# A change to a kernel

A Trainium2 kernel in raw Bass. Each change is traced through the code before it is run; then its result is given, and at the end why.

## The inputs

From the reference program:

~~~python
D_MODEL = 1024
BATCH = 1
SEQ = 256
DEPTH = 1
D_FF = 2816
PLE_DIM = 256
HG_HEADS = 4
HG_KDIM = 128
HG_VDIM = 128
HG_FDIM = HG_HEADS * HG_KDIM
HG_WIDTH = HG_HEADS * HG_VDIM
CHUNK = 64
MLA_HEADS = 4
Q_LORA = 256
KV_LORA = 128
NOPE_DIM = 128
ROPE_DIM = 64
V_DIM = 128
QK_DIM = NOPE_DIM + ROPE_DIM
MLA_WIDTH = MLA_HEADS * V_DIM
QBLOCK = 128
ROPE_THETA = 10000.0
MIX_WIDTH = HG_WIDTH + MLA_WIDTH
IN_SIZES = (HG_FDIM, HG_FDIM, HG_WIDTH, HG_WIDTH, Q_LORA, KV_LORA, ROPE_DIM)
IN_WIDTH = sum(IN_SIZES)
EPS = 1e-6
POOL_GROUPS = 4
POOL_WINDOWS = (2, 4, 8, 16)
POOL_GROUP_W = 128
POOL_W = POOL_GROUPS * POOL_GROUP_W
POOL_OUT_GROUP_W = D_MODEL // POOL_GROUPS
ATTN_HEADS = 16
HEAD_DIM = 64
ATTN_W = ATTN_HEADS * HEAD_DIM
Q_BLOCK = 128
N_BRANCH = 2
IN_W = POOL_W + 3 * ATTN_W + ATTN_HEADS + N_BRANCH * D_MODEL
PEER_HEADS = 8
N_KEYS = 128
N_EXPERTS = N_KEYS * N_KEYS
PEER_HALF = 128
PEER_KEY_DIM = 2 * PEER_HALF
PEER_TOPK = 16
TOK_CHUNK = 128
N_MOD = 6
def setup_inputs(seed=0):
    out = dict(first_inputs(seed))
    for name, value in second_inputs(seed + 1).items():
        if name != "x":
            out[name + "_2"] = value
    return out
def setup_inputs(seed=0):
    import zlib
    import numpy as np
    out = dict(_drawn_inputs(seed))
    spreads = {}
    factors = {'ln_ffn1': 4.16,
     'ln_mix': 2.889,
     'hg_out_norm': 4.942,
     'q_a_norm': 8.0,
     'kv_a_norm': 7.815,
     'ln_ffn2': 5.098,
     'ln_ple': 64.0,
     'norm1_g_2': 4.739,
     'pool_scale_2': 6.008,
     'norm2_g_2': 31.832,
     'final_g_2': 7.905}
    for name, (base, spread) in spreads.items():
        noise = np.random.default_rng([zlib.crc32(name.encode()), seed]).standard_normal(out[name].shape)
        drawn = base * np.exp(spread * noise) if base else spread * noise
        out[name] = __import__('jax').numpy.asarray(drawn.astype(out[name].dtype))
    for name, factor in factors.items():
        out[name] = (out[name] * factor).astype(out[name].dtype)
    return out
~~~

## The kernel

This version passes the check below. Parts that the changes do not touch are left out, as marked.

~~~python
from contextlib import ExitStack
import numpy as np
import concourse.bass as bass
from concourse import mybir
P = 128
T = 256
TB = T // P
D = 1024
C = D // P
FF = 2816
FC = FF // P
FB = FF // T
HH = 4
ROPE = 64
QK = 128 + ROPE
AH = 16
AD = 64
PH = 8
NK = 128
TK = 16
EPS = 1e-6
# ... lines 22 to 26 left out
MODS = 6 * D // T
# ... lines 28 to 32 left out
GROUPS = TK // GROUP
FEW = 4
DIAGS = 8
UNITS = PH * TB
# ... lines 37 to 57 left out
S_END = S_PQ + PH
# ... lines 59 to 77 left out
def pick_groups(j):
    sizes = [GROUP] * GROUPS if j < UNITS - 1 else [GROUP, 2, 2, 2, 2, 1, 1, 1, 1]
    return [(q, sum(sizes[:q]), size) for q, size in enumerate(sizes)]
def tensor_order():
    def weighs(first, upto):
        return [("weigh", g) for g in range(first, upto)]
    def queries(first, upto):
        return [("query", hd) for hd in range(first, upto)]
    return (queries(0, 4) + weighs(0, 8) + queries(4, 5) + weighs(8, 12) + queries(5, 6) + weighs(12, 16)
            + queries(6, 7) + weighs(16, 24) + queries(7, 8) + weighs(24, UNITS * TK))
def query_home(hd):
    return 6 + hd if hd < RAW else hd - RAW
def row_homes():
    homes = [(buffer, None) for buffer in range(PH, SLOTS)]
    for step, n in tensor_order():
        homes.append((query_home(n), ("queried", n + 2)) if step == "query" else (homes[n][0], ("weighed", n + 1)))
# ... lines 94 to 99 stand in the diff
    return f"landed_rows{buffer}", 16 * sum(b == buffer for b, _ in HOMES[:g + 1])
def columns(widths):
    at, out = 0, {}
    for name, width in widths:
        out[name] = (at, at + width)
        at += width
    return out, at
VEC, N_VEC = columns([("ffn1", C), ("mix", C), ("ffn2", C), ("ple", C), ("final1", C), ("norm1", C),
                      ("norm2", C), ("pool_scale", C), ("hg_norm", HH), ("q_a", 2), ("kv_a", 1),
                      ("lb", 2 * HH), ("c", C), ("b_mod", 6 * C), ("b_f", 1)])
CON, N_CON = columns([("ident", P), ("swap", ROPE), ("causal", 2 * P), ("iota", TK), ("inv_freq", 1),
                      ("is_value", 1), ("not_value", 1), ("sel_q", AH), ("sel_k", AH)])
SMALL, N_SMALL = columns([("w_q_up", 2 * HH * QK), ("w_kv_up", HH * 2 * P), ("w_ple", 2 * D),
                          ("w_pool", 4 * T)])
class Chain:
# ... lines 115 to 122 left out
    def apart(self):
        self.eng.sem_inc(self.waited, 1)
# ... lines 125 to 129 left out
def program(nc, a, out):
    with ExitStack() as ctx:
        sems = {}
        def S(name):
            if name not in sems:
                sems[name] = ctx.enter_context(nc.semaphore(name))
            return sems[name]
        def sb(name, shape, dt=F32):
            return ctx.enter_context(nc.sbuf_tensor(name, shape, dt))
        ps = ctx.enter_context(nc.psum_tensor("ps", [P, 8, 512], F32))
# ... lines 140 to 143 left out
        keys = sb("keys", [P, 2 * PH, P])
        with nc.sbuf_tensor("rows_l", [P, 2 * D], F32) as rows_l:
# ... lines 146 to 150 left out
        ones = sb("ones", [P, P])
        zeros = sb("zeros", [P, P])
# ... lines 153 to 157 left out
        lb = sb("lb", [P, 8, HH])
        sin = sb("sin", [ROPE, T])
        with nc.sbuf_tensor("rows_s", [P, 2 * D], F32) as rows_s:
# ... lines 161 to 165 left out
        rinv = sb("rinv", [P, 2 * TB])
        with nc.sbuf_tensor("rows_w", [P, 4, 2 * D], F32) as rows_w:
# ... lines 168 to 170 left out
        with nc.sbuf_tensor("rows_x", [P, 2, 2 * D], F32) as rows_x:
# ... lines 172 to 190 left out
        def K(name, rows=P):
            lo, hi = CON[name]
            return con[0:rows, lo:hi]
        ident = K("ident")
# ... lines 195 to 225 left out
        at = 0
# ... lines 227 to 236 left out
        gtrow, fgrow = small[:, PH * 512:PH * 512 + D], e["qT"]
        gtb = inv_count[:, :, :].rearrange("p g t -> p (g t)").rearrange("p (c t) -> p c t", c=C)
        rows_a = heads(e["rows"], 6)
        out_rows = h[:, :, :].rearrange("p c t -> p (c t)").rearrange("p (b n) -> p b n", b=TB)
        scores = small[:, 0:PH * 512].rearrange("p (h b n) -> p h b n", h=PH, b=TB)
        squares = scores[:, 0:4, 0, :]
# ... lines 243 to 259 left out
        def expert_rows(g):
            return buffer(HOMES[g][0])
        def diagonal(g):
            home = (silu, pT)[g % DIAGS // 4][:, :, :].rearrange("p c t -> p (c t)")
            return home[:, g % 4 * P:(g % 4 + 1) * P]
        def unit(j):
            few = e["few"][:, j % FEW * 96:(j % FEW + 1) * 96]
            return {"expo": few[:, 0:16], "total": few[:, 16:17], "less": few[:, 17:18], "inv": few[:, 18:19],
# ... lines 268 to 276 left out
        def _(sp):
            def row(src, at):
                return src[at, :, :] if isinstance(at, int) else src[bass.ds(at, 1), :, :].rearrange("a p n -> p (a n)")
            def load(slot, turn=0):
                r, src = slot % RAW, row(a["w"], turn + slot)
                if slot >= RAW:
                    for t in range(2):
                        name, n = low_part(2 * (slot - RAW) + t)
                        sp.wait_ge(S(name), turn + n)
                        if not isinstance(turn, int):
                            sp.sem_inc(S("sp_waited"), 1)
                sp.dma_start(ring[:, r, :], src).then_inc(S(f"landed{r}"), 16)
            def load_mod(j, turn=0):
                r, src = j % MOD_RING, row(a["wmod"], turn + j)
                if j >= MOD_RING or not isinstance(turn, int):
                    sp.wait_ge(S("mod_summed"), turn + (j - MOD_RING + 1))
                sp.dma_start(wm[:, r, :, :].rearrange("p k n -> p (k n)"), src
                             ).then_inc(S(f"mod_landed{r}"), 16)
            def load_later(i):
                if i in (0, 2, 4):
                    at = slice(i * N_SMALL // 6, (i + 2) * N_SMALL // 6)
                    sp.dma_start(small[:, at], a["small"][:, at]).then_inc(S("small_landed"), 16)
                if i == 1:
                    sp.dma_start(lev_mask[:, :, :], a["lev_mask"]).then_inc(S("small_landed"), 16)
                if i == 3:
                    sp.dma_start(inv_count[:, :, :].rearrange("p g t -> p (g t)"),
                                 a["inv_count"].partition_broadcast(P).rearrange("p a t -> p (a t)")
                                 ).then_inc(S("small_landed"), 16)
                if i == 5:
                    sp.dma_start(wf[:, :, :], a["wf"]).then_inc(S("small_landed"), 16)
                    sp.dma_start(pT[:, :, :], a["p"]).then_inc(S("p_landed"), 16)
                if i == 6:
                    sp.dma_start(keys[:, :, :], a["keys"]).then_inc(S("small_landed"), 16)
            def swiglu(slot, mod):
# ... lines 311 to 318 left out
                with sp.Fori(1, turns) as i:
# ... lines 320 to 328 left out
            for half in range(2):
                at = slice(half * C // 2, (half + 1) * C // 2)
                sp.dma_start(h[:, at, :], a["x"][:, at, :]).then_inc(S(f"x_landed{half}"), 16)
# ... lines 332 to 336 left out
            sp.wait_ge(S("tiles_done"), tiles_after(S_OUT))
# ... lines 338 to 340 left out
            def load_query(hd):
                sp.dma_start(buffer(query_home(hd)), row(a["w"], weight_slot(S_PQ + hd))
                             ).then_inc(S(f"query_landed{hd}"), 16)
            sp.wait_ge(S("attended"), 5)
            sp.wait_ge(S("low_x"), 7 * C)
            for hd in range(RAW, 2 * RAW):
                load_query(hd)
            for hd in range(RAW):
                load(weight_slot(S_PQ + hd))
            for hd in range(2 * RAW, PH):
                load_query(hd)
# ... lines 352 to 358 stand in the diff
            mm = nc.tensor.matmul
            def bank(n, turn=0):
                if n >= BANKS:
                    pe.wait_ge(S("banks_freed"), turn + (n - BANKS + 1))
                return n % BANKS
            def split_tile(tile, turn=0):
                name, n = low_part(tile)
# ... lines 366 to 385 left out
            def tokens(n):
# ... lines 387 to 392 left out
                for b in range(TB):
                    for k in range(C):
                        cols = slice(b * P, (b + 1) * P)
# ... lines 396 to 400 left out
            def modulation(n, turn=0):
                pe.wait_ge(S("mod_summed"), turn + (n + MOD_RING))
                for j in range(2 * MOD_RING):
                    to = ps[:, 7, 2 * n + j:2 * n + j + 1] if isinstance(turn, int) else \
                        ps[:, 7, bass.ds(turn * 2 + (2 * n + j), 1)]
                    last = mm(to, mod_sum[:, j // 2, (j % 2) * P:(j % 2 + 1) * P], ones[:, 0:1], start=True, stop=True)
                last.then_inc(S("mod_read"), 1)
            def keep_busy(n, bank):
                for _ in range(n):
                    mm(ps[:, bank, 3 * P:4 * P], ones[:, :], ones[:, :], start=True, stop=True, skip_group_check=True)
            def sums_of_tokens(bank, x, c):
                if c == 0:
                    mm(ps[:, bank, 0:T], zeros[:, :], ones[:, :].unsqueeze(1).to_broadcast([P, TB, P]), start=True,
                       stop=False, skip_group_check=True)
                for b in range(TB):
                    last = mm(ps[:, bank, b * P:(b + 1) * P], x[:, c, b * P:(b + 1) * P], ones[:, :], start=False,
                              stop=(c == C - 1), skip_group_check=True)
# ... lines 418 to 425 left out
            def spread(m):
                pe.wait_ge(S("root_inverted"), m + 1)
                for b in range(TB):
                    last = mm(ps[:, 4, T + b * P:T + (b + 1) * P], rinv[:, b:b + 1].to_broadcast([P, P]), ident,
                              start=True, stop=True, skip_group_check=True)
                last.then_inc(S("spread"), 1)
            def swiglu(n, mod, blocks_before, m, split_at):
# ... lines 433 to 436 left out
                with pe.Fori(1, turns) as i:
# ... lines 438 to 562 left out
            def latent_sums():
# ... lines 564 to 567 left out
                mm(to[:, 1, :], ones[:, :], csq[:, 2, :], start=True, stop=True).then_inc(S("latent_ready"), 1)
# ... lines 569 to 704 left out
            def fa_value(group):
                def value(hd):
                    head = 4 * group + hd
                    rows = slice((hd % 2) * AD, (hd % 2 + 1) * AD)
# ... lines 709 to 772 left out
            def query_weights(hd):
                if hd < RAW:
                    slot = weight_slot(S_PQ + hd)
                    pe.wait_ge(S(f"landed{slot % RAW}"), 16 * (slot // RAW + 1))
# ... lines 777 to 786 left out
            def first_query():
                w = query_weights(0)
                for b in range(TB):
                    cols = slice(b * P, (b + 1) * P)
                    for k in range(C):
                        if b == 0:
                            pe.wait_ge(S("shifted"), C + k + 1)
                        for t in range(2):
                            last = mm(ps[:, first_banks[b], t * P:(t + 1) * P], w[t][:, k, :], sq[:, k, cols],
                                      start=False, stop=(k == C - 1), skip_group_check=True)
# ... lines 797 to 808 left out
            def key_scores(hd):
                r = (S_PQ + hd) % BANKS
                pe.wait_ge(S("queries_copied"), hd + 2)
                for b in range(TB):
# ... lines 813 to 817 left out
            def turn_around(src, n):
# ... lines 819 to 821 left out
                elif turned == 1:
                    pe.wait_ge(S("banks_freed"), S_PQ + 1)
                else:
                    pe.wait_ge(S("turned_copied"), turned - 1)
                b, half = n // 2, n % 2
                for c in range(4):
                    last = nc.tensor.transpose(ps[:, 6 + turned % 2, c * P:(c + 1) * P],
                                               src[:, half * 4 + c, b * P:(b + 1) * P], ident)
                last.then_inc(S("turned"), 1)
# ... lines 831 to 849 stand in the diff
            assert TK % SLOTS == 0 and TK % DIAGS == 0
            first_query()
            for step, n in tensor_order():
                if step == "weigh" and n < LOOPED * TK:
                    weigh(4, n // TK, n % TK, expert_rows(n), n == 0)
                    if n == 27:
                        key_scores(PH - 1)
# ... lines 857 to 863 left out
                if step == "query" and n >= 2:
                    query(n, lambda: key_scores(n - 1))
                    if n == 2:
                        for part in range(2, 4):
                            turn_around(sq, part)
            turn_residual()
            pe.wait_ge(S("turned_copied"), 6)
# ... lines 871 to 878 stand in the diff
            own = Chain(act, S("act_own"), S("act_waited"))
            act.dma_start(vec[:, :], a["vec"]).then_inc(S("vec_landed"), 16)
            act.dma_start(con[:, :], a["con"]).then_inc(S("con_landed"), 16)
            act.dma_start(posi[:, :], a["pos"].partition_broadcast(ROPE).rearrange("p a t -> p (a t)")
                          ).then_inc(S("pos_landed"), 16)
            def square(m, c):
                if m == 0:
# ... lines 886 to 892 left out
                scale = coef[:, 3 * C + c:3 * C + c + 1] if m == 4 else 1.0
                fn(sq[:, c, :], h[:, c, :], ACT.Square, scale=scale).then_inc(S("squared"), 1)
            def plain_square(c):
                fn(ga[:, c, :], h[:, c, :], ACT.Square).then_inc(S("plain_squared"), 1)
            def load_root():
                fn(std[:, 1, 4:5], eps[:, 0:1], ACT.Sqrt)
            def root(m):
                act.wait_ge(S("sum_ready"), m + 1)
                fn(std[:, 0, 0:TB], ps[:, 4, 0:T:P], ACT.Sqrt, bias=eps[:, 1:2] if m == 4 else eps[:, 0:1], scale=1.0 / D
# ... lines 902 to 913 left out
            def high(tile, turn=0):
                slot = tile // 2
                if tile % 2 == 0:
                    act.wait_ge(S(f"landed{slot % RAW}"), turn * (16 // RAW) + 16 * (slot // RAW + 1))
# ... lines 918 to 920 left out
                fn(whi[:, tile % TILES, :], ring[:, slot % RAW, at:at + TILE], ACT.Copy).then_inc(S("high_w"), 1)
# ... lines 922 to 930 left out
            def high_x(c, x=sq):
                fn(nh[:, c, :], x[:, c, :], ACT.Copy).then_inc(S("high_x"), 1)
# ... lines 933 to 945 left out
            def bounds_exp():
                act.wait_ge(S("lb_shifted"), 1)
                fn(lb[:, 2:4, :], lb[:, 0:2, :], ACT.Exp).then_inc(S("lb_exp"), 1)
            def sines():
                act.wait_ge(S("angle"), 1)
                own(fn(sin[:, :], ang[:, 0, :], ACT.Sin))
                fn(cos[:, :], ang[:, 0, :], ACT.Sin, scale=0.5).then_inc(S("sines"), 1)
            def gate(n, b, before, turn=0):
# ... lines 954 to 959 left out
                fn(gh[:, 2 * b:2 * b + 2, :] if isinstance(b, int) else gh[:, bass.ds(b * 2, 2), :],
                   silu[:, :, :], ACT.Copy).then_inc(S("high_gu"), 1)
# ... lines 962 to 998 left out
            fn(csq[:, 0:2, :], cq[:, 0:2, :], ACT.Square).then_inc(S("latent_squared"), 1)
# ... lines 1000 to 1002 left out
            fn(csq[:, 2, :], cq[:, 2, :], ACT.Square).then_inc(S("latent_squared"), 1)
# ... lines 1004 to 1014 left out
            fn(std[:, 1, :], ps[:, 6, T:2 * T], ACT.Sqrt, bias=eps[:, 0:1], scale=1.0 / P).then_inc(S("latent_copied"), 1)
# ... lines 1016 to 1032 left out
            fn(m["o"], ps[:, 0:2, :].rearrange("p b n -> p (b n)"), ACT.Copy).then_inc(S("hg_copied"), 1)
            act.wait_ge(S("hg_sums"), 1)
            fn(ostd[:, :, :].rearrange("p h t -> p (h t)"), ps[:, 2:4, :].rearrange("p b n -> p (b n)"), ACT.Sqrt,
               bias=eps[:, 0:1], scale=1.0 / P).then_inc(S("hg_std"), 1)
# ... lines 1037 to 1043 left out
            def turned_probs(n, prT):
# ... lines 1045 to 1047 left out
                fn(prT, ps[:, 5:8, :].rearrange("p b n -> p (b n)"), ACT.Copy).then_inc(S("probsT_copied"), 1)
# ... lines 1049 to 1085 left out
            fn(std[:, 1, 0:TB], ps[:, 7, 0:T:P], ACT.Sqrt, bias=eps[:, 0:1], scale=1.0 / D).then_inc(S("plain_std"), 1)
# ... lines 1087 to 1089 left out
            for dst, base in ((qp, S_IN2), (kp, S_IN2 + 4)):
                for j in range(4):
# ... lines 1092 to 1094 left out
                    copied(base + j, fn(dst[AD:P, 4 * j + 1:4 * j + 4:2, :], src[AD:P, :, :], ACT.Copy))
# ... lines 1096 to 1099 left out
            for j in range(4):
                product(S_IN2 + 8 + j)
                copied(S_IN2 + 8 + j, fn(v2[:, :, j * T:(j + 1) * T], pair((S_IN2 + 8 + j) % BANKS), ACT.Copy))
            def in2_out(j):
                slot = S_IN2 + 12 + j
                product(slot)
                if j < 2:
                    copied(slot, fn(up[:, 2 * j:2 * j + 2, 16:16 + T], pair(slot % BANKS), ACT.Copy))
# ... lines 1108 to 1144 left out
            def gate_exp(j):
                u = unit(j)
                act.wait_ge(S("chosen"), j + 1)
                fn(u["expo"], u["vals"][:, 32:48], ACT.Exp, bias=u["less"], accum_out=u["total"]
                   ).then_inc(S("gates_exp"), 1)
            def turned_out(to):
                nonlocal turned
                act.wait_ge(S("turned"), turned + 1)
                fn(to, ps[:, 6 + turned % 2, :], ACT.Copy).then_inc(S("turned_copied"), 1)
                turned += 1
            def first_out(b):
                act.wait_ge(S("queried"), b + 1)
                fn(qT[:, 0:2, b * P:(b + 1) * P], heads(ps[:, (S_PQ % BANKS, 5)[b], 0:T], 2), ACT.Copy
                   ).then_inc(S("queries_copied"), 1)
                act.wait_ge(S("key_scores"), b + 1)
                fn(scores[:, 0, b, :], ps[:, 6 + b, 0:T], ACT.Copy).then_inc(S(("first_copied", "banks_freed")[b]), 1)
            def query_out(hd):
# ... lines 1162 to 1164 left out
                fn(qT[:, hd % 2 * 2:hd % 2 * 2 + 2, :], pair((S_PQ + hd) % BANKS), ACT.Copy
                   ).then_inc(S("queries_copied"), 1)
            def scores_out(hd):
                act.wait_ge(S("key_scores"), hd + 2)
                fn(scores[:, hd, :, :].rearrange("p b n -> p (b n)"), ps[:, (S_PQ + hd) % BANKS, :], ACT.Copy
                   ).then_inc(S("banks_freed"), 1)
            def activate(j, q, first, size):
                u = unit(j)
                act.wait_ge(S("dotted"), j * TK + first + size)
# ... lines 1174 to 1176 left out
                for k in range(first, first + size):
                    g = j * TK + k
                    if g >= DIAGS:
                        act.wait_ge(S("weighed"), g - DIAGS + 1)
                    fn(diagonal(g), ident, ACT.Copy, scale=u["w"][:, k:k + 1]).then_inc(S("diagonals"), 1)
            def finish(b):
                if b == 1:
# ... lines 1184 to 1191 stand in the diff
                act.wait_ge(S("first_half"), b + 1)
                fn(lb[:, 6 + b, 0:1], lb[:, 4 + b, 1:2], ACT.Sqrt, bias=lb[:, 6 + b, 2:3], scale=1.0 / D
                   ).then_inc(S("last_std"), 1)
            act.wait_ge(S("banks_freed"), S_PQ)
            first_out(0)
            first_out(1)
# ... lines 1198 to 1200 left out
            for n in range(2):
                turned_out(gtrow[:, n * 512:(n + 1) * 512])
# ... lines 1203 to 1209 left out
            fn(lb[:, 7, 3:4], eps[:, 0:1], ACT.Gelu)
# ... lines 1211 to 1228 left out
            act.dma_start(fgrow, a["final_g"].partition_broadcast(P).rearrange("p a t -> p (a t)")
# ... lines 1230 to 1232 left out
            for j in range(LOOPED, UNITS):
                for q, first, size in pick_groups(j):
                    activate(j, q, first, size)
                if j + AHEAD < UNITS:
                    gate_exp(j + AHEAD)
                if j == PH + 1:
# ... lines 1239 to 1248 stand in the diff
            own = Chain(dve, S("dve_own"), S("dve_waited"))
            def cols(ap, n):
                return ap.unsqueeze(2).to_broadcast([ap.shape[0], ap.shape[1], n])
            def over(ap, n):
                return ap.unsqueeze(1).to_broadcast([ap.shape[0], n, ap.shape[1]])
            def inverse_std(m):
                dve.wait_ge(S("std_ready"), m + 1)
                v.reciprocal(rinv[:, 0:TB], std[:, 0, 0:TB]).then_inc(S("root_inverted"), 1)
# ... lines 1257 to 1279 left out
            def low_shifted(at, first):
                for c in range(C):
                    dve.wait_ge(S("high_x"), at * C + c + 1)
                    v.scalar_tensor_tensor(nl[:, c, :], sq[:, c, :], mod[:, first + c:first + c + 1],
                                           nh[:, c, :].bitcast(F32), ALU.add, ALU.subtract).then_inc(S("low_x"), 1)
# ... lines 1285 to 1290 left out
            def angles(part):
                if part == 0:
                    rows = V("lb", 0, 2 * HH).rearrange("p (r h) -> p r h", r=2)
                    own(v.tensor_tensor(lb[:, 4, :], rows[:, 0, :], rows[:, 1, :], ALU.max))
                    v.tensor_tensor(lb[:, 0:2, :], rows, over(lb[:, 4, :], 2), ALU.subtract).then_inc(S("lb_shifted"), 1)
# ... lines 1296 to 1300 left out
                    own(v.tensor_scalar(ang[:, 2, :], ang[:, 1, :], ROUND, None, ALU.add))
                else:
                    own(v.tensor_scalar(ang[:, 1, :], ang[:, 2, :], ROUND, None, ALU.subtract))
                    for part in TURN:
                        own(v.scalar_tensor_tensor(ang[:, 0, :], ang[:, 1, :], -part, ang[:, 0, :], ALU.mult, ALU.add))
                    v.tensor_scalar(ang[:, 0, :], ang[:, 0, :], HALF_TURN, -HALF_TURN, ALU.min, ALU.max
                                    ).then_inc(S("angle"), 1)
            def bounds():
                dve.wait_ge(S("sines"), 1)
                own(v.tensor_tensor(ang[:, 2, :], cos[:, :], cos[:, :], ALU.mult))
                own(v.tensor_scalar(cos[:, :], ang[:, 2, :], -2.0, 1.0, ALU.mult, ALU.add))
                dve.wait_ge(S("lb_exp"), 1)
                own(v.tensor_tensor(lb[:, 4, :], lb[:, 2, :], lb[:, 3, :], ALU.add))
                own(v.reciprocal(lb[:, 5, :], lb[:, 4, :]))
                own(v.tensor_tensor(lb[:, 0, :], lb[:, 2, :], lb[:, 5, :], ALU.mult))
                own(v.tensor_scalar(lb[:, 1, :], lb[:, 0, :], -1.0, 1.0, ALU.mult, ALU.add))
            def gated(n, b, before, turn=0):
# ... lines 1318 to 1322 left out
                at = slice(2 * b, 2 * b + 2) if isinstance(b, int) else bass.ds(b * 2, 2)
                v.tensor_tensor(gl[:, at, :], silu[:, :, :], gh[:, at, :].bitcast(F32), ALU.subtract
                                ).then_inc(S("low_gu"), 1)
            def weighted(j, pairs, turn=0, part=None):
# ... lines 1327 to 1333 left out
                for k in {None: range(1, C), 0: range(1, C // 2), 1: range(C // 2, C)}[part]:
                    own(v.scalar_tensor_tensor(to, wm[:, r, k, :], V("c", k), to, ALU.mult, ALU.add))
                if part in (None, 1):
                    dve.sem_inc(S("mod_summed"), 1)
# ... lines 1338 to 1357 left out
            def half_residual(slot, mod):
                turns = FB // 2
                for j in range(C):
                    product(slot + j)
                    v.scalar_tensor_tensor(h[:, j, :], ps[:, (slot + j) % BANKS, 0:T], 0.5, h[:, j, :], ALU.mult,
                                           ALU.add).then_inc(S("banks_freed"), 1)
# ... lines 1364 to 1371 left out
            dve.sem_inc(S("gain_squared"), 1)
# ... lines 1373 to 1393 left out
            def widen(n):
# ... lines 1395 to 1397 left out
                whole = src[:, 0:blocks].rearrange("p (n two) -> p n two", two=2)
# ... lines 1399 to 1403 left out
                dve.sem_inc(S("level_operands"), 1)
# ... lines 1405 to 1416 left out
            for n in range(2, LEVELS + 1):
# ... lines 1418 to 1422 left out
                if n >= 5:
# ... lines 1424 to 1429 left out
                    dve.sem_inc(S("rotated"), 1)
            dve.wait_ge(S("level_ready"), LEVELS + 2)
            v.tensor_copy(m["sc7"], ps[:, 4, :]).then_inc(S("scores_built"), 1)
            v.tensor_tensor(rot[0:ROPE, :, :], rot[0:ROPE, :, :], rt[0:ROPE, :, :], ALU.add).then_inc(S("rope_done"), 1)
# ... lines 1434 to 1445 left out
            def inverses(n, at):
                st = at["st"]
                for b in range(TB):
                    dve.wait_ge(S("probs_exp"), TB * n + b + 1)
# ... lines 1450 to 1478 left out
            for j in range(4):
# ... lines 1480 to 1486 left out
                dve.sem_inc(S("ple_added"), 1)
# ... lines 1488 to 1497 left out
            v.reciprocal(rinv[:, TB:2 * TB], std[:, 1, 0:TB]).then_inc(S("plain_inverted"), 1)
# ... lines 1499 to 1541 left out
            def branch(g):
# ... lines 1543 to 1545 left out
                v.tensor_tensor(gb[:, two, :], gb[:, two, :], ga[:, two, :], ALU.add).then_inc(S("branches"), 1)
            scale = float(AD) ** -0.5
# ... lines 1548 to 1561 left out
            logits(4, s, scale)
# ... lines 1563 to 1578 left out
            for j in range(4):
                product(S_OUT2 + j)
                for t in range(2):
                    c = 2 * j + t
                    ins = v.scalar_tensor_tensor(h[:, c, :], pair((S_OUT2 + j) % BANKS)[:, t, :],
                                                 mod[:, 2 * C + c:2 * C + c + 1], h[:, c, :], ALU.mult, ALU.add)
                ins.then_inc(S("banks_freed"), 1)
            modulated_norm(5, V("norm2", 0, C), 4 * C)
            v.tensor_tensor(gtb, cols(mod[:, 5 * C:6 * C], P),
                            ones[:, :].unsqueeze(1).to_broadcast([P, C, P]), ALU.mult).then_inc(S("gate_columns"), 1)
# ... lines 1589 to 1597 left out
            def choose_keys(j, p):
                head, b = j % PH, j // PH
# ... lines 1600 to 1605 left out
            def choose_pairs(j):
                u = unit(j)
                own(v.tensor_copy(work[:, 512:544], index))
                own(v.tensor_tensor(cand.rearrange("p (i j) -> p i j", i=TK), cols(u["vals"][:, 0:TK], TK),
                                    over(u["vals"][:, TK:2 * TK], TK), ALU.add))
                top16(cand, u["vals"][:, 32:48], index[:, 0:16], work[:, 256:512])
                v.tensor_scalar(u["less"], u["vals"][:, 32:33], -1.0, None, ALU.mult).then_inc(S("chosen"), 1)
            def choose_experts(j):
                own(v.tensor_scalar(index[:, 16:32], index[:, 0:16], TK - 1, None, ALU.bitwise_and))
                own(v.tensor_scalar(index[:, 0:16], index[:, 0:16], 4, None, ALU.logical_shift_right))
                own(v.tensor_copy(work[:, 544:576], index))
                hot = e["oh"].rearrange("p (k j) -> p k j", j=TK)
                own(v.tensor_tensor(hot, cols(work[:, 544:576], TK), over(iota, 2 * TK), ALU.is_equal))
                hot4 = e["oh"].rearrange("p (s k j) -> p s k j", s=2, j=TK)
                lists = work[:, 512:544].rearrange("p (s j) -> p s j", s=2).unsqueeze(2).to_broadcast([P, 2, TK, TK])
                own(v.tensor_tensor(hot4, hot4, lists, ALU.mult))
                own(v.tensor_reduce(work[:, 576:608], hot, AX, ALU.add))
                if j >= FEW:
                    dve.wait_ge(S("weighed"), (j - FEW + 1) * TK)
                v.scalar_tensor_tensor(unit(j)["index"], work[:, 576:592], float(NK), work[:, 592:608],
                                       ALU.mult, ALU.add).then_inc(S("indices"), 1)
            def choose(j, part):
                if j >= UNITS:
# ... lines 1629 to 1631 left out
                elif part == 2:
# ... lines 1633 to 1635 left out
            def dots(j, first, size):
                u = unit(j)
                for k in range(first, first + size):
                    g = j * TK + k
                    landed, n = rows_landed(g)
                    dve.wait_ge(S(landed), n)
                    own(v.tensor_tensor_reduce(out=e["junk"], in0=expert_rows(g)[:, 0:D], in1=h2[:, j // PH, :], scale=1.0,
                                               scalar=0.0, op0=ALU.mult, op1=ALU.add, accum_out=u["dots"][:, k:k + 1]))
                    dve.sem_inc(S("dotted"), 1)
            def weigh(j, q, first, size):
                u, at = unit(j), slice(first, first + size)
                if q == 0:
                    dve.wait_ge(S("gates_exp"), j + 1)
                    own(v.reciprocal(u["inv"], u["total"]))
# ... lines 1650 to 1668 stand in the diff
            def scaled_first():
                inverse(0)
# ... lines 1671 to 1684 stand in the diff
            choose(1, 1)
            choose(1, 2)
            dve.wait_ge(S("turned_copied"), 2)
            dots(0, 0, GROUP)
            weigh(0, 0, 0, GROUP)
            choose(1, 3)
            dots(0, GROUP, GROUP)
            weigh(0, 1, GROUP, GROUP)
            choose(AHEAD, 0)
            choose(AHEAD, 1)
            for j in range(UNITS):
                if j == PH:
                    dve.wait_ge(S("turned_copied"), 6)
                for q, first, size in pick_groups(j):
                    if j == 0 and q < 2:
                        continue
# ... lines 1701 to 1714 stand in the diff
            g = nc.gpsimd
            own = Chain(pool, S("pool_own"), S("pool_waited"))
            g.memset(eps[:, 0:1], EPS)
            g.memset(eps[:, 1:2], EPS * EPS)
            g.memset(zeros[:, :], 0.0)
            g.memset(ones[:, :], 1.0).then_inc(S("constants"), 2)
# ... lines 1721 to 1724 left out
            def swiglu(n):
                turns = FB // 2
                with pool.Fori(0, turns) as i:
# ... lines 1728 to 1746 left out
            pool.sem_inc(S("padded"), 1)
# ... lines 1748 to 1752 left out
            for dst, src, first, lag in ((s1, up, 0, 1), (s2, s1, 1, 2), (s4, s2, 1, 4), (s8, s4, 1, 8)):
                groups = dst.shape[1]
                own(g.tensor_tensor(dst[:, :, t0:t0 + T], src[:, first:first + groups, t0:t0 + T],
                                    src[:, first:first + groups, t0 - lag:t0 - lag + T], ALU.add))
# ... lines 1757 to 1764 left out
            def fetch(j, k):
                g = j * TK + k
# ... lines 1767 to 1770 left out
                    pool.wait_ge(S(freed[0]), freed[1])
                if home == SLOTS - 1 and not freed:
                    pool.wait_ge(S("turned"), 4)
                nc.gpsimd.indirect_dma_start(buffer(home), None, a["expert_uv"],
                                             bass.IndirectOffsetOnAxis(ap=unit(j)["index"][:, k:k + 1], axis=0)
                                             ).then_inc(S(f"landed_rows{home}"), 16)
# ... lines 1777 to 1782 stand in the diff
ROUND = float(1.5 * 2 ** 23)
def constants():
    con = np.zeros((P, N_CON), np.float32)
    def put(name, value, rows=P):
        con[:rows, CON[name][0]:CON[name][1]] = value
    put("ident", np.eye(P))
    swap = np.zeros((ROPE, ROPE))
    half = ROPE // 2
    for i in range(half):
        swap[i + half, i] = -1.0
        swap[i, i + half] = 1.0
    put("swap", swap, ROPE)
    tri = np.where(np.arange(P)[:, None] >= np.arange(P)[None, :], 0.0, NEG)
    put("causal", np.concatenate([np.zeros((P, P)), tri], 1))
    put("iota", np.arange(TK)[None, :])
    inv = (10000.0 ** (-np.arange(half, dtype=np.float64) / half)).astype(np.float32)
    put("inv_freq", np.concatenate([inv, inv])[:, None], ROPE)
    rows = np.arange(P) % 64
    put("is_value", (rows < AH)[:, None].astype(np.float32))
    put("not_value", ((rows >= AH) & (rows < 2 * AH))[:, None].astype(np.float32))
    put("sel_q", (rows[:, None] == AH + np.arange(AH)[None, :]).astype(np.float32))
    put("sel_k", (rows[:, None] == np.arange(AH)[None, :]).astype(np.float32))
    at = np.arange(P)
    masks = np.zeros((P, LEVELS + 1, P), np.int32)
# ... lines 1807 to 1812 left out
def kernel(**inputs):
# ... lines 1814 to 1826 left out
        both = [blocks(w[0]).reshape(FB, 2 * C, P, P) for w in (gate, up)]
        return np.stack(both, 1).reshape(-1, P, P)
    latent = np.concatenate([w_in[:, 2048:2496], np.zeros((D, 64), np.float32)], 1)
# ... lines 1830 to 1842 left out
    wf = np.zeros((D, 96), np.float32)
    b_f = np.zeros((P, 1), np.float32)
    for at in (0, 16, 64, 80):
        wf[:, at:at + AH] = f_cols
        b_f[at:at + AH, 0] = x["b_f_2"][0]
    table = {"ffn1": "ln_ffn1", "mix": "ln_mix", "ffn2": "ln_ffn2", "ple": "ln_ple", "final1": "ln_final",
             "norm1": "norm1_g_2", "norm2": "norm2_g_2", "pool_scale": "pool_scale_2", "hg_norm": "hg_out_norm",
             "q_a": "q_a_norm", "kv_a": "kv_a_norm", "lb": "hg_lb_logits", "c": "c_2", "b_mod": "b_mod_2"}
    vec = np.concatenate([b_f if n == "b_f" else by_feature(x[table[n]]) for n in VEC], 1)
    small = np.concatenate([slots(x["w_q_up"][0], HH * QK)[0], x["w_kv_up"][0], slots(x["w_ple_proj"][0], D)[0],
                            x["w_pool_2"][0].transpose(1, 0, 2).reshape(P, 4 * T)], 1)
    arrays = {
# ... lines 1855 to 1860 left out
        "keys": x["peer_sub_keys_2"][0].reshape(2 * PH, NK, P).transpose(2, 0, 1),
        "expert_uv": np.concatenate([x["peer_u_2"][0], x["peer_v_2"][0]], 1),
        "final_g": x["final_g_2"].reshape(1, D),
# ... lines 1864 to 1874 left out
~~~

## The check

Each version is built for the chip and then run in the instruction-level simulator with its race detector on. The run must end, and the outputs must be finite and agree with the reference within bounds. A version can fail by a data race, a semaphore race, a deadlock, NaN or inf, wrong values, a read of memory that it has not written, or a refusal by the build. The simulator fills memory that was never written with NaN and refuses most reads of bytes that still belong to an earlier tile.

## Change 1, to the kernel above

~~~diff
--- before.py
+++ after.py
@@ -94,6 +94,7 @@
     return homes[:UNITS * TK]
 HOMES = row_homes()
 LOOPED = 2
+LATE = 6
 assert all(HOMES[g][0] == HOMES[g - TK][0] for g in range((LOOPED + 1) * TK, UNITS * TK))
 def rows_landed(g):
     buffer = HOMES[g][0]
@@ -352,7 +353,7 @@
             sp.wait_ge(S("out_ready"), 1)
             sp.dma_start(out[0:P, :], out_rows[:, 0, :]).then_inc(S("stored"), 16)
             sp.wait_ge(S("out_ready"), 2)
-            sp.dma_start(out[P:T, 0:512], out_rows[:, 1, 0:512]).then_inc(S("stored"), 16)
+            sp.dma_start(out[P:T, 512:D], out_rows[:, 1, 512:D]).then_inc(S("stored"), 16)
             sp.wait_ge(S("stored"), 16 * 3)
         @block.tensor
         def _(pe):
@@ -831,19 +832,38 @@
                 turned += 1
             def turn_residual():
                 pe.wait_ge(S("banks_freed"), S_END)
-                for b in range(TB):
-                    for c in range(C):
-                        last = nc.tensor.transpose(ps[:, 2 * b + c // 4, (c % 4) * P:(c % 4 + 1) * P],
-                                                   h[:, c, b * P:(b + 1) * P], ident)
+                for c in range(C):
+                    nc.tensor.transpose(ps[:, c // 4, (c % 4) * P:(c % 4 + 1) * P], h[:, c, 0:P], ident)
+                for x in range(2):
+                    mm(ps[:, 2 + x, :], zeros[:, :], ones[:, :].unsqueeze(1).to_broadcast([P, 4, P]), start=True,
+                       stop=False, skip_group_check=True)
+                    for c in range(4):
+                        last = mm(ps[:, 2 + x, c * P:(c + 1) * P], h[:, 4 * x + c, P:T], ident, start=False, stop=False,
+                                  skip_group_check=True)
                 last.then_inc(S("residual_turned"), 1)
             def weigh(acc, j, k, rows, first=False):
                 pe.wait_ge(S("diagonals"), j * TK + (k + 1))
                 half = mm(ps[:, acc, :], diagonal(k), rows[:, D:D + 512], start=first, stop=False,
                           skip_group_check=True)
-                if k == TK - 1:
+                if k == (TK - 1 if acc == 4 else TK - LATE - 1):
                     half.then_inc(S("half_weighed"), 1)
                 mm(ps[:, acc + 1, :], diagonal(k), rows[:, D + 512:2 * D], start=first, stop=False,
                    skip_group_check=True).then_inc(S("weighed"), 1)
+            def weigh_late(k, rows):
+                for x in range(2):
+                    if x == 0:
+                        pe.wait_ge(S("diagonals"), (UNITS - 1) * TK + k + 1)
+                    pe.wait_ge(S("rows_scaled"), 2 * (k - TK + LATE) + x + 1)
+                    half = mm(ps[:, 2 + x, :], diagonal(k), rows[:, D + x * 512:D + (x + 1) * 512], start=False,
+                              stop=(k == TK - 1), skip_group_check=True)
+                    if x == 1:
+                        half.then_inc(S("weighed"), 1)
+                    elif k == TK - 1:
+                        half.then_inc(S("half_final"), 1)
+            def add_gated(x):
+                pe.wait_ge(S("summed"), 2 + x + 1)
+                mm(ps[:, 2 + x, :], ident, out_rows[:, 1, x * 512:(x + 1) * 512], start=False, stop=False,
+                   skip_group_check=True)
             def weigh_unit(acc, j, opens=False):
                 for k in range(TK):
                     weigh(acc, j, k, expert_rows(LOOPED * TK + k), opens and k == 0)
@@ -871,8 +891,16 @@
             with pe.Fori(LOOPED, PH) as j:
                 weigh_unit(4, j)
             weigh_unit(6, PH, opens=True)
-            with pe.Fori(PH + 1, 2 * PH) as j:
+            with pe.Fori(PH + 1, 2 * PH - 1) as j:
                 weigh_unit(6, j)
+            for k in range(TK):
+                rows = expert_rows((UNITS - 1) * TK + k)
+                if k < TK - LATE:
+                    weigh(6, UNITS - 1, k, rows)
+                else:
+                    weigh_late(k, rows)
+                if k in (TK - 4, TK - 3):
+                    add_gated(k - TK + 4)
         @block.scalar
         def _(act):
             fn = nc.scalar.activation
@@ -1184,8 +1212,14 @@
                     fn(lb[:, 7, 3:4], eps[:, 0:1], ACT.Sqrt)
                 for x in range(2):
                     at = slice(x * 512, (x + 1) * 512)
-                    act.wait_ge(S("summed"), 2 * b + x + 1)
-                    fn(squares[:, 2 * x:2 * x + 2, :], out_rows[:, b, at].rearrange("p (k n) -> p k n", k=2), ACT.Square,
+                    if b == 0:
+                        act.wait_ge(S("summed"), x + 1)
+                    elif x == 0:
+                        act.wait_ge(S("half_final"), 1)
+                    else:
+                        act.wait_ge(S("weighed"), UNITS * TK)
+                    whole = ps[:, 2 + x, :] if b else out_rows[:, 0, at]
+                    fn(squares[:, 2 * x:2 * x + 2, :], whole.rearrange("p (k n) -> p k n", k=2), ACT.Square,
                        accum_out=lb[:, 4 + b, x:x + 1]
                        ).then_inc(S("squares_summed"), 1)
                 act.wait_ge(S("squares_summed"), 2 * b + 2)
@@ -1239,10 +1273,10 @@
                     finish(0)
             finish(1)
             act.wait_ge(S("inverted"), 1)
-            act.wait_ge(S("gained"), 2)
-            fn(out_rows[:, 1, 512:D], e["junk"][:, 512:D], ACT.Copy, scale=lb[:, 7, 1:2]).then_inc(S("second_ready"), 1)
+            act.wait_ge(S("gained"), 1)
+            fn(out_rows[:, 1, 0:512], e["junk"][:, 0:512], ACT.Copy, scale=lb[:, 7, 1:2]).then_inc(S("second_ready"), 1)
             act.wait_ge(S("second_ready"), 1)
-            act.dma_start(out[P:T, 512:D], out_rows[:, 1, 512:D]).then_inc(S("stored"), 16)
+            act.dma_start(out[P:T, 0:512], out_rows[:, 1, 0:512]).then_inc(S("stored"), 16)
         @block.vector
         def _(dve):
             v = nc.vector
@@ -1650,19 +1684,28 @@
                 dve.wait_ge(S("gelu_ready"), j * GROUPS + q + 1)
                 v.scalar_tensor_tensor(u["w"][:, at], u["act"][:, at], u["inv"], u["expo"][:, at], ALU.mult, ALU.mult
                                        ).then_inc(S("weights"), 1)
-            def total(b):
+            def first_half(b):
+                dve.wait_ge(S("squares_summed"), 2 * b + 1)
+                v.tensor_scalar(lb[:, 6 + b, 2:3], lb[:, 4 + b, 0:1], 1.0 / D, EPS, ALU.mult, ALU.add
+                                ).then_inc(S("first_half"), 1)
+            def total_first():
                 for x in range(2):
                     at = slice(x * 512, (x + 1) * 512)
                     if x == 0:
-                        dve.wait_ge(S("half_weighed"), (b + 1) * PH)
+                        dve.wait_ge(S("half_weighed"), PH)
                     else:
-                        dve.wait_ge(S("weighed"), (b + 1) * PH * TK)
-                    own(v.tensor_tensor(e["junk"][:, at], ps[:, 4 + 2 * b + x, :], gtrow[:, at], ALU.mult))
-                    own(v.tensor_tensor(out_rows[:, b, at], e["junk"][:, at], ps[:, 2 * b + x, :], ALU.add))
+                        dve.wait_ge(S("weighed"), PH * TK)
+                    own(v.tensor_tensor(e["junk"][:, at], ps[:, 4 + x, :], gtrow[:, at], ALU.mult))
+                    own(v.tensor_tensor(out_rows[:, 0, at], e["junk"][:, at], ps[:, x, :], ALU.add))
                     dve.sem_inc(S("summed"), 1)
-                dve.wait_ge(S("squares_summed"), 2 * b + 1)
-                v.tensor_scalar(lb[:, 6 + b, 2:3], lb[:, 4 + b, 0:1], 1.0 / D, EPS, ALU.mult, ALU.add
-                                ).then_inc(S("first_half"), 1)
+                first_half(0)
+            def gated_last(x):
+                at = slice(x * 512, (x + 1) * 512)
+                if x == 0:
+                    dve.wait_ge(S("half_weighed"), 2 * PH)
+                else:
+                    dve.wait_ge(S("weighed"), UNITS * TK - LATE)
+                v.tensor_tensor(out_rows[:, 1, at], ps[:, 6 + x, :], gtrow[:, at], ALU.mult).then_inc(S("summed"), 1)
             def inverse(b):
                 dve.wait_ge(S("last_std"), b + 1)
                 own(v.reciprocal(lb[:, 6 + b, 1:2], lb[:, 6 + b, 0:1]))
@@ -1671,14 +1714,12 @@
                 v.scalar_tensor_tensor(out_rows[:, 0, :], out_rows[:, 0, :], lb[:, 6, 1:2], fgrow, ALU.mult, ALU.mult
                                        ).then_inc(S("out_ready"), 1)
             def scaled_last():
-                for x in range(2):
-                    at = slice(x * 512, (x + 1) * 512)
-                    own(v.tensor_tensor(e["junk"][:, at], out_rows[:, 1, at], fgrow[:, at], ALU.mult))
-                    dve.sem_inc(S("gained"), 1)
+                first_half(1)
+                v.tensor_tensor(e["junk"][:, 0:512], ps[:, 2, :], fgrow[:, 0:512], ALU.mult).then_inc(S("gained"), 1)
                 inverse(1)
                 dve.sem_inc(S("inverted"), 1)
-                v.tensor_scalar(out_rows[:, 1, 0:512], e["junk"][:, 0:512], lb[:, 7, 1:2], None, ALU.mult
-                                ).then_inc(S("out_ready"), 1)
+                v.scalar_tensor_tensor(out_rows[:, 1, 512:D], ps[:, 3, :], lb[:, 7, 1:2], fgrow[:, 512:D], ALU.mult, ALU.mult
+                                       ).then_inc(S("out_ready"), 1)
             for part in range(GROUPS):
                 choose(0, part)
             choose(1, 0)
@@ -1701,14 +1742,15 @@
                     dots(j, first, size)
                     choose(j + AHEAD, q)
                     weigh(j, q, first, size)
+                    if j == UNITS - 1 and q in (4, 5):
+                        gated_last(q - 4)
                 if j == PH + 1:
                     dve.wait_ge(S("turned_copied"), 6)
                     dve.wait_ge(S("residual_turned"), 1)
                     dve.wait_ge(S("final_landed"), 16)
-                    total(0)
+                    total_first()
                 if j == PH + 2:
                     scaled_first()
-            total(1)
             scaled_last()
         @block.gpsimd
         def _(pool):
@@ -1777,6 +1819,14 @@
             for j in range(UNITS):
                 for k in range(TK):
                     fetch(j, k)
+            pool.wait_ge(S("turned_copied"), 4)
+            for k in range(TK - LATE, TK):
+                pick = (UNITS - 1) * TK + k
+                landed, n = rows_landed(pick)
+                pool.wait_ge(S(landed), n)
+                for x in range(2):
+                    half = expert_rows(pick)[:, D + x * 512:D + (x + 1) * 512]
+                    g.tensor_tensor(half, half, gtrow[:, x * 512:(x + 1) * 512], ALU.mult).then_inc(S("rows_scaled"), 1)
 TURN = (6.28125, 0.0019350051879882812, 3.01991598e-07)
 TURN_INV = float(1.0 / (2.0 * np.pi))
 HALF_TURN = 3.1415925
~~~

### Trace

1. Hunks in order.
   - `LATE = 6` is added.
   - SP's last store moves to columns 512:D.
   - `turn_residual` builds banks 2 and 3 by matmul.
   - `weigh` raises `half_weighed` at another k for acc 6. `weigh_late` and `add_gated` are new (banks 2, 3; semaphores `rows_scaled`, `half_final`, `summed`).
   - The PE loop ends at unit 14, and unit 15 is unrolled.
   - ACT `finish(1)` reads PSUM banks 2 and 3. ACT's final copy and store move to columns 0:512.
   - DVE `total` becomes `total_first`, `first_half` and `gated_last`. `scaled_last` reads banks 2 and 3.
   - Pool scales six row buffers by `gtrow`.

2. Residual. Each of banks 2 and 3 gets a zero matmul over 512 columns with `start=True`, then four `start=False` matmuls with `h[:, 4x+c, P:T]` stationary and `ident` moving, giving h.T plus zero. The Trainium skill's PSUM page says a first matmul clears the bits of its bank's zero region, and matmuls without the flag add where the bit is set. The zero matmul sets all 512 columns, so all later writes add. Transposes touch only banks 0 and 1 here. `banks_freed >= S_END` still stands in front. After `turn_residual` the printed PE code opens groups only in banks 6 and 7 and continues bank 4/5, so the bits of 2 and 3 survive.

3. `half_weighed`. Acc 4 has units 0..7 at k=15: 8 increments. Acc 6 has units 8..15 at k = 16-6-1 = 9: 8 more, the unrolled unit included. `total_first` waits 8, reached at unit 7, k=15. Could unit 8's early increment meet it? It follows on the same queue as the ninth, so no. `gated_last(0)` waits 16, met at unit 15, k=9. `gated_last(1)` waits `weighed >= 250`, which is 240+10, also k=9. After that PE writes only banks 2 and 3, so DVE's reads of banks 6 and 7 meet no PE write; bank 7 may be written while bank 6 is read, which is another bank.

4. Unit 15 on PE. `weigh(6, 15, k, rows)` waits diagonals 240+k+1; `diagonal(k)` equals `diagonal(240+k)` because DIAGS divides TK. `weigh_late(10)` waits diagonals 251 and `rows_scaled` 1 then 2; k=15 waits 256 and 11, 12. Pool gives 6*2 = 12 increments. `weighed` reaches 256 through the x=1 branch, and `half_final` rises once.

5. Is there a cycle? The sizes for unit 15 need GROUP=4: starts 0,4,6,8,10,12,13,14,15. DVE runs q=4 (k=10,11) and then `gated_last(0)`, which needs k=9 weighed. Its weights came at q=3, and ACT's diagonal 249 needs `weighed` 242; nothing there needs later DVE work. After q=5 (k=12), `gated_last(1)` needs 250, already independent of late rows. PE calls `add_gated(0)` after k=12, waiting `summed` 3, and `add_gated(1)` after k=13, waiting 4. Weights for 13 come at q=6, after both `gated_last` calls have been issued. `total_first` gave 2, and each `gated_last` one, so 3 and 4 are exact. ACT's diagonal 255 needs `weighed` 248. No cycle forms.

6. Pool. The fetch loop finishes first; it needs `indices` and freed buffers, with no tie to `rows_scaled`. Then each late pick waits its `landed_rows` total, the last for that buffer. Are the buffers distinct within a unit? `TK % SLOTS == 0` and homes starting at `range(PH, SLOTS)` give SLOTS 16, and each home returns only through its own predecessor; so no later fetch overwrites. Pool writes columns D:2D while DVE `dots` reads `[:, 0:D]`, which is disjoint. PE reads D:2D after `rows_scaled`. Both operands are SBUF, legal for Pool.

7. Does `turned_copied >= 4` cover `gtrow`? The decisive calls are partly left out. Fetch waits `turned` 4 for the last buffer on first use, and DVE waits 6 before unit 8's second-half `h2`. ACT prints the `gtrow` copies three hidden lines after `first_out(1)`. This fits `gtrow` as copies 3 and 4, though it is not proved. In time there is large slack as well: Pool arrives after unit 15's fetches, whose freed waits follow unit 14's weighing, and PE passed `turned_copied >= 6` before its loops. That orders `gtrow` regardless: unit 15's fetch of a buffer waits on a `weighed` count from after that wait.

8. `out_rows[:, 1]` aliases h chunks 4..7. DVE waited `residual_turned` at j=9, and `gated_last` writes at j=15, so PE's reads of h are finished. `add_gated` reads it after `summed`. The later overwrites by ACT (0:512) and DVE (512:D) follow `half_final` or `weighed` 256, increments on later matmuls; the Trainium skill's TensorE page says matmuls start and complete in program order.

9. `finish`. For b=0 the waits are 1 and 2, as before. For b=1, x=0 reads bank 2 after `half_final` while PE writes bank 3; x=1 reads bank 3 after 256. `squares` takes [P,2,256] against 512 columns: equal. DVE's `first_half(1)` waits `squares_summed` 3, so ACT has left bank 2 before DVE reads it for `junk`. Does DVE meet ACT on bank 3? It reads bank 3 only after `last_std` 2, which follows `squares_summed` 4. ACT's square x=0 is not gated by any later DVE work, so `first_half(1)` cannot deadlock.

10. Tail. `gained` now rises once and ACT waits 1; `inverse(1)` chains lb[:, 7, 1:2] with `own`. Each DVE instruction has one PSUM input, against fgrow or gtrow in SBUF. ACT stores 0:512, SP 512:D after `out_ready` 2, and `stored` totals 48. All of row block 1 is covered once.

11. Arithmetic: residual + gt*early + sum of diag*(row*gt) equals the old acc*gt + residual, with only rounding changes.

12. No fault found. The riskiest new access is Pool's in-place scaling of live rows; `pool.wait_ge(S(landed), n)` and PE's `rows_scaled` waits close it. A pass is forecast, with the hidden turn order the remaining doubt.

Verdict before the run: it passes the check (chance of passing: 85 in 100).

### Result

The version passed the check. It also gave the right result on a Trainium2 chip.

## Why change 1 passed

A near version failed with a data race:

~~~text
PsumBankConflict: PSUM bank conflict (core 0): Activation READ(ps) and the earlier DVE READ(ps) both use PSUM bank 2, partitions 0-31, and nothing orders them: the earlier instruction is DVE instruction #1727 and engine Activation is only synchronized with DVE instructions through #1726.
Prior Instruction I-11711 : DVE TensorTensor wait:S[half_final]>=1 out=[dt.float32@arena_set+15360:[[18608, 128], [1, 512]]] in=[dt.float32@ps_set+1024:[[4096, 128], [1, 512]], dt.float32@arena_set:[[18608, 128], [1, 512]]] op=AluOpType.mult  update:S[gained]++1
[cut]
~~~

From that version to this one:

~~~diff
--- before.py
+++ after.py
@@ -833,8 +833,12 @@
             def turn_residual():
                 pe.wait_ge(S("banks_freed"), S_END)
-                for b in range(TB):
-                    for c in range(C):
-                        last = nc.tensor.transpose(ps[:, 2 * b + c // 4, (c % 4) * P:(c % 4 + 1) * P],
-                                                   h[:, c, b * P:(b + 1) * P], ident)
+                for c in range(C):
+                    nc.tensor.transpose(ps[:, c // 4, (c % 4) * P:(c % 4 + 1) * P], h[:, c, 0:P], ident)
+                for x in range(2):
+                    mm(ps[:, 2 + x, :], zeros[:, :], ones[:, :].unsqueeze(1).to_broadcast([P, 4, P]), start=True,
+                       stop=False, skip_group_check=True)
+                    for c in range(4):
+                        last = mm(ps[:, 2 + x, c * P:(c + 1) * P], h[:, 4 * x + c, P:T], ident, start=False, stop=False,
+                                  skip_group_check=True)
                 last.then_inc(S("residual_turned"), 1)
             def weigh(acc, j, k, rows, first=False):
@@ -1711,10 +1715,8 @@
                                        ).then_inc(S("out_ready"), 1)
             def scaled_last():
-                dve.wait_ge(S("half_final"), 1)
+                first_half(1)
                 v.tensor_tensor(e["junk"][:, 0:512], ps[:, 2, :], fgrow[:, 0:512], ALU.mult).then_inc(S("gained"), 1)
-                first_half(1)
                 inverse(1)
                 dve.sem_inc(S("inverted"), 1)
-                dve.wait_ge(S("weighed"), UNITS * TK)
                 v.scalar_tensor_tensor(out_rows[:, 1, 512:D], ps[:, 3, :], lb[:, 7, 1:2], fgrow[:, 512:D], ALU.mult, ALU.mult
                                        ).then_inc(S("out_ready"), 1)
~~~

The easiest place to break is bank 2 at the tail, which ACT squares and DVE multiplies by `fgrow`. A PSUM bank conflict counts even between two reads: the message names Activation READ and DVE READ on bank 2, partitions 0-31, and the Trainium skill's PSUM page says the same of the chip.

In the near version DVE's multiply waited only `half_final` >= 1, the same semaphore on which ACT's x=0 square starts, so both engines could read `ps[:, 2, :]` together. Here `scaled_last` opens with `first_half(1)`, whose line `dve.wait_ge(S("squares_summed"), 2 * b + 1)` waits for 3. ACT's `finish(0)` raises the first two, so the third is raised on completion of the bank 2 square: DVE starts after it. That square itself follows `half_final`, so the dropped wait is implied.

For bank 3, DVE's last read follows `inverse(1)`, which waits `last_std` 2; ACT issues that after waiting `squares_summed` 4, so the dropped `weighed` wait is implied too.

The near diff also replaces the transposes into banks 2 and 3 by matmuls onto a zero group. The message says nothing about that; whether it mattered is not run.

The trace in hindsight. Step 9 decided it: `squares_summed` 3 before DVE's bank 2 read, and `last_std` 2 before bank 3. Step 6's "home returns only through its own predecessor" leaves out one source: `row_homes` also brings in `query_home(n)` with `("queried", n + 2)`, but only for eight early picks. Its conclusion stands through the printed assert `HOMES[g][0] == HOMES[g - TK][0]` from g = 48 on: units 3 to 15 repeat their homes, though distinctness of the 16 rests on the list's construction. Step 5's GROUP=4 was inferred from the unit list, which sums to 4+2+2+2+2+1+1+1+1 = 16. Step 7 rested partly on left-out `turned_out` calls, but the new `pool.wait_ge(S("turned_copied"), 4)` and the result settle that doubt.

To carry over. When a change lets two engines read a PSUM accumulator in place, check that one engine's read waits on the other's completion, not merely on the matmul that both follow, since two reads of one bank and quadrant also collide.
